# A change to a kernel

A Trainium2 kernel in raw Bass. Each change is traced through the code before it is run; then its result is given, and at the end why.

## The inputs

From the reference program:

~~~python
D_MODEL = 1024
BATCH = 1
SEQ = 512
DEPTH = 1
HEAD_DIM = 64
N_ATTN_HEADS = 8
N_KV_GROUPS = 2
HEADS_PER_GROUP = N_ATTN_HEADS // N_KV_GROUPS
ATTN_WIDTH = N_ATTN_HEADS * HEAD_DIM
CONV_WIDTH = D_MODEL - ATTN_WIDTH
KV_WIDTH = N_KV_GROUPS * HEAD_DIM
N_BRANCH = 3
CMP_BLOCK = 32
CMP_STRIDE = 16
CMP_HIDDEN = 4 * HEAD_DIM
SEL_BLOCK = 64
SEL_TOPK = 16
WINDOW = 512
Q_BLOCK = 128
CONV_K = 3
D_FF = 4 * D_MODEL
IN_WIDTH = ATTN_WIDTH + 6 * KV_WIDTH + N_BRANCH * N_ATTN_HEADS + 3 * CONV_WIDTH
EPS = 1e-6
NEG = -1e30
FORCE_BONUS = 1e4
CHUNK = 64
N_MOD = 6
M_HEADS = 4
M_QK_DIM = 128
M_V_DIM = 256
M_QK_WIDTH = M_HEADS * M_QK_DIM
M_V_WIDTH = M_HEADS * M_V_DIM
CONV_WIDTH_2 = 4
A_HEADS = 8
Q_LORA = 384
KV_LORA = 256
QK_NOPE = 128
QK_ROPE = 64
V_HEAD = 128
A_V_WIDTH = A_HEADS * V_HEAD
ROPE_THETA = 10000.0
N_BRANCHES = 2
IN_SIZES = (M_QK_WIDTH, M_QK_WIDTH, M_V_WIDTH, M_V_WIDTH, M_HEADS, M_HEADS,
            Q_LORA, KV_LORA, QK_ROPE, N_BRANCHES * D_MODEL)
def setup_inputs(seed=0):
    out = dict(first_inputs(seed))
    for name, value in second_inputs(seed + 1).items():
        if name != "x":
            out[name + "_2"] = value
    return out
def setup_inputs(seed=0):
    import zlib
    import numpy as np
    out = dict(_drawn_inputs(seed))
    spreads = {}
    factors = {'g_q': 7.37,
     'g_k': 8.0,
     'b_cmp1': 8.0,
     'b_cmp2': 7.417,
     'g_out': 3.832,
     'g_ffn_norm': 3.667,
     'mod_b_2': 4.92,
     'norm1_g_2': 8.0,
     'conv_w_2': 2.841,
     'conv_b_2': 200.0,
     'igate_b_2': 200.0,
     'fgate_b_2': 7.639,
     'q_norm_g_2': 8.0,
     'kv_norm_g_2': 8.0,
     'w_uq_2': 4.741,
     'norm2_g_2': 7.352,
     'b_group_2': 7.872,
     'b_router_2': 26.764,
     'final_norm_g_2': 21.048}
    for name, (base, spread) in spreads.items():
        noise = np.random.default_rng([zlib.crc32(name.encode()), seed]).standard_normal(out[name].shape)
        drawn = base * np.exp(spread * noise) if base else spread * noise
        out[name] = __import__('jax').numpy.asarray(drawn.astype(out[name].dtype))
    for name, factor in factors.items():
        out[name] = (out[name] * factor).astype(out[name].dtype)
    return out
~~~

## The kernel

This version passes the check below. Parts that the changes do not touch are left out, as marked.

~~~python
from contextlib import ExitStack
import concourse.bass as bass
import numpy as np
from concourse import mybir
F32 = mybir.dt.float32
F32R = mybir.dt.float32r
I32 = mybir.dt.int32
ALU = mybir.AluOpType
ACT = mybir.ActivationFunctionType
AX = mybir.AxisListType
P = 128
T = 512
D = 1024
NT = T // P
KT = D // P
PC = 256
PIECE = KT * PC
# ... lines 18 to 43 left out
NSLOT = 7
# ... lines 45 to 51 stand in the diff
            + [(n, j) for j in range(4) for n in ("ga", "ba")]
# ... lines 53 to 69 left out
PAR = columns([("g_mix", 8), ("g_ffn", 8), ("g_out", 8), ("g_q", 1), ("g_k", 3), ("b_cmp1", 4), ("pe", 32),
# ... lines 71 to 74 left out
SMW = columns([("gl", KT * 24)])
SMW2 = columns([("if", KT * 8), ("gr", KT * 36)])
# ... lines 77 to 79 left out
CMP_LAG = 4
# ... lines 81 to 89 stand in the diff
    g += [(("q", j), t, "a") for j in range(2) for t in range(2)]
# ... lines 91 to 102 stand in the diff
    g += [("wo", i, "v") for i in range(4, 16)]
    g += [("h1", f, "v") for f in range(KT)]
    m = 0
    for r in range(FQ):
# ... lines 107 to 111 left out
        for j in range(4):
            if j % 2:
                g += [("down", (r * 2 + j // 2) * 4 + t, "v") for t in range(NT)]
# ... lines 115 to 127 stand in the diff
    g += [("c3", t, "a") for t in range(6)]
# ... lines 129 to 156 left out
    where, before, last, ring = [], [], {}, 0
    for n, (what, i, _) in enumerate(GROUPS):
        if what in ATTENTION_BANKS:
# ... lines 160 to 178 left out
        elif k in ("hc", "cg", "bg"):
# ... lines 180 to 184 left out
        elif k in ("om", "vm", "wout"):
# ... lines 186 to 190 left out
        elif k in ("c3", "gm", "bm", "ga", "ba"):
# ... lines 192 to 196 left out
        elif k in ("qr", "kn", "va"):
# ... lines 198 to 205 left out
def build(nc, x, wp, par_d, con_d, smw_d, bias_d, par2_d, smw2_d, tab2_d, tab3_d, wexp, out):
    with ExitStack() as ctx:
# ... lines 208 to 210 left out
        def S(name):
            if name not in sems:
                sems[name] = ctx.enter_context(nc.semaphore(name))
            return sems[name]
        X = sb("X", NT * D)
        raw = sb("raw", 2 * PIECE)
        par = sb("par", PAR["_"][1])
        con = sb("con", CON["_"][1])
        smh, sml = sb("smh", SMW2["_"][1], F32R), sb("sml", SMW2["_"][1], F32R)
# ... lines 220 to 236 left out
        smw = arena[:, 0:SMW["_"][1]]
        smw2 = arena[:, 0:SMW2["_"][1]]
        x_spill = nc.dram_tensor("x_spill", (P, NT * D), F32).ap()
        Xv = X[:, :].rearrange("p (t n) -> p t n", t=NT)
        def AR(a, n):
            return arena[:, a:a + n]
        def cols(t, table, name):
            a, b = table[name]
            return t[:, a:b]
# ... lines 246 to 250 left out
        cmpm = AR(5120, 128).rearrange("p (q i) -> p q i", q=NT)
# ... lines 252 to 258 stand in the diff
        csv, cpv = gu_y[:, 2048:3072], gu_y[:, 3072:4096]
# ... lines 260 to 285 left out
        hraw = AR(12416, 4096).rearrange("p (t n) -> p t n", t=NT)
        blkh = Yh[:, 2048:4032].rearrange("p (c k n) -> p c k n", c=2, k=16)
        blkl = Yl[:, 0:1984].rearrange("p (c k n) -> p c k n", c=2, k=16)
        Hhv, Hlv = (t[:, :].rearrange("p (k n) -> p k n", k=KT) for t in (Hh, Hl))
# ... lines 290 to 299 left out
        ss = small(NT)
        ms = small(NT)
        rstd = small(NT)
# ... lines 303 to 305 left out
        gates = small(96).rearrange("p (t n) -> p t n", t=NT)
# ... lines 307 to 317 left out
        modv = modc.rearrange("p (m k) -> p m k", m=6)
        nst[0] = 64
        ss2, ms2, rstd2 = small(NT), small(NT), small(NT)
        aff1, aff2, shift_neg = small(KT), small(KT), small(KT)
# ... lines 322 to 336 left out
        hraw2 = AR(8192, 4096).rearrange("p (t n) -> p t n", t=NT)
        qkT = AR(0, 4096).rearrange("p (f n) -> p f n", f=8)
        To = AR(4096, 4096).rearrange("p (t n) -> p t n", t=NT)
# ... lines 340 to 346 left out
        htmp = AR(17536, 1024).rearrange("p (r n) -> p r n", r=2)
        causal = AR(17924, 512)
        vm = Xv
# ... lines 350 to 364 left out
        va = Xv
# ... lines 366 to 429 left out
        SA = [ctx.enter_context(nc.psum_tensor(f"SA{i}", [P, 512], F32)) for i in range(2)]
# ... lines 431 to 433 left out
        TABLES = dict(smw=16, bias=32, second_tables=64, causal=80, cos=96, chunk=112, tab3=128, final_g=144)
        SPL = {p: n for n, p in enumerate(split_pieces())}
        ORDER = all_pieces()
        def wait_group(eng, what, i):
            eng.wait_ge(S("group_filled"), GIDX[what, i] + 1)
            return BANKS[WHERE[GIDX[what, i]]]
        def free_group(ins, what, i):
            ins.then_inc(S("bank_freed_" + GROUPS[GIDX[what, i]][2]), 1)
        def wait_freed(eng, what, i):
            e, n = freed_count(GIDX[what, i])
            eng.wait_ge(S("bank_freed_" + e), n)
# ... lines 445 to 448 left out
        def split_pair(s):
            if s == THIRD:
                return third[:, 0:PIECE], third[:, PIECE:2 * PIECE]
            a = ((s + (s > THIRD)) % 2) * PIECE
            return wh[:, a:a + PIECE], wl[:, a:a + PIECE]
# ... lines 454 to 488 left out
        def _(sp):
            def expert_gu(b):
# ... lines 491 to 502 stand in the diff
# ... lines 503 to 506 left out
                elif SPL[p] >= 2:
                    sp.wait_ge(S("low_split"), SPL[p] - 1)
                if p == ("ga", 2):
# ... lines 510 to 512 left out
# ... lines 513 to 529 stand in the diff
                    wait_freed(sp, "bm", 7)
                    sp.wait_ge(S("kr_normed"), 1)
                    sp.dma_start(AR(12288, 256), tab2_d[:, 0:256]).then_inc(S("tables_loaded"), 16)
                if p == ("va",):
                    wait_group(sp, "krT", 0)
                    wait_group(sp, "cT2", 4)
                    sp.dma_start(chunk, tab2_d[:, 768:1280]).then_inc(S("tables_loaded"), 16)
# ... lines 537 to 604 left out
        def _(pool):
            c = [0]
            def own(ins):
                c[0] += 1
                ins.then_inc(S("pool_step"), 1)
                pool.wait_ge(S("pool_step"), c[0])
            def low(p):
                s = SPL[p]
                pool.wait_ge(S("high_split"), s + 1)
                whole, (high, low_) = wait_raw(pool, p), split_pair(s)
                high = high.bitcast(F32)
                for q in range(4):
                    part = slice(q * (PIECE // 4), (q + 1) * (PIECE // 4))
# ... lines 618 to 636 stand in the diff
            for j in range(2):
# ... lines 638 to 640 left out
                pool.tensor_tensor(rq, mq, mhalf.unsqueeze(2).to_broadcast([P, NT, 4]), ALU.pow).then_inc(S("rstd_q"), 1)
# ... lines 642 to 649 left out
            rstd_of(rqk[:, 0:4], msqk[:, 0:4], ssqk[:, 0:4], NT, 512).then_inc(S("rstd_attn"), 1)
            low(sp_list[16])
            wait_freed(pool, "csq", 0)
            rstd_of(rqk[:, 4:8], msqk[:, 4:8], ssqk[:, 4:8], NT, 512).then_inc(S("rstd_conv"), 1)
            for p in sp_list[17:20]:
# ... lines 655 to 672 stand in the diff
            for p in sp_list[NB1:NC3]:
# ... lines 674 to 678 left out
# ... lines 679 to 686 stand in the diff
# ... lines 687 to 726 left out
        def _(act):
            c = [0]
            def own(ins):
                c[0] += 1
                ins.then_inc(S("act_step"), 1)
                act.wait_ge(S("act_step"), c[0])
            sp_list = split_pieces()
            def high(s):
                if s >= len(sp_list):
                    return
                if s >= 2 and s != THIRD:
                    wait_used(act, sp_list[held_until(s)])
# ... lines 739 to 770 stand in the diff
                for t in range(2):
# ... lines 772 to 779 left out
                    if s == 2 and t == 0:
                        wait_freed(act, "cT", 3)
                        for cc in range(2):
# ... lines 783 to 792 stand in the diff
# ... lines 793 to 796 left out
            def keys_high(c4):
                b = wait_group(act, "kT", c4)
                act.activation(kTh[:, c4, :], b[:, :], ACT.Copy, scale=cols(par, PAR, "g_k")[:, 1 + c4 // 2:2 + c4 // 2]).then_inc(S("heads_high"), 1)
# ... lines 800 to 808 left out
# ... lines 809 to 814 stand in the diff
# ... lines 815 to 817 left out
                act.activation(SP[:, u % 2, 0:nk], SP[:, u % 2, 0:nk], ACT.Exp, scale=-1.0, bias=nmax[:, u % 2:u % 2 + 1],
                               accum_out=rsum[:, ((u // 8) % 2) * 8 + h:((u // 8) % 2) * 8 + h + 1]).then_inc(S("probs_ready"), 1)
            for t in range(len(units) + 3):
# ... lines 821 to 824 left out
# ... lines 825 to 830 stand in the diff
# ... lines 831 to 860 left out
            for r in range(FQ):
                for j in range(4):
                    high(s)
                    s += 1
                    for f in range(2):
# ... lines 866 to 873 left out
                        act.activation(Yhv[:, 2 * j + f, :], frelu[:, i % 2, :], ACT.Square).then_inc(S("ffn_high"), 1)
                for j in range(4):
                    high(s)
# ... lines 877 to 919 stand in the diff
                    s += 1
                b = wait_group(act, "qk", i)
# ... lines 922 to 926 left out
                if i >= 1:
                    act.wait_ge(S("conv2_done"), i)
                    act.activation(cth[:, (i - 1) % 2, :], cacc[:, (i - 1) % 2, :], ACT.Tanh, scale=0.5).then_inc(S("conv2_tanh"), 1)
# ... lines 930 to 932 left out
            act.activation(cth[:, 1, :], cacc[:, 1, :], ACT.Tanh, scale=0.5).then_inc(S("conv2_tanh"), 1)
# ... lines 934 to 942 stand in the diff
                s += 1
                half = j // 2
                for t in range(NT if j % 2 else 0):
                    b = wait_group(act, "vm", 4 * half + t)
# ... lines 947 to 1052 left out
            for t in range(2):
                act.activation(xn[:, t, :], Xv[:, t, :], ACT.Square, accum_out=ss2[:, t:t + 1])
            for n in range(5):
# ... lines 1056 to 1062 stand in the diff
            act.activation(gex, gsh, ACT.Exp).then_inc(S("group_exp"), 1)
# ... lines 1064 to 1090 left out
            for t in range(NT):
# ... lines 1092 to 1095 left out
                else:
                    act.wait_ge(S("x_final"), 2 if t else 1)
                    act.activation(r12[:, t, 0, :], Xv[:, t, :], ACT.Square, accum_out=ssf[:, t:t + 1]).then_inc(S("ss_f"), 1)
        @block.vector
        def _(dve):
            c = [0]
            def own(ins):
                c[0] += 1
# ... lines 1104 to 1120 stand in the diff
                    dve.wait_ge(S(what + "_high"), f + 1)
                    free_group(dve.scalar_tensor_tensor(dst[:, f, :], b[:, :], scale[:, f:f + 1], high[:, f, :].bitcast(F32),
                                                        ALU.mult, ALU.subtract), what, f)
            def low(s):
                p = split_pieces()[s]
                dve.wait_ge(S("high_split"), s + 1)
                whole, (high, low_) = wait_raw(dve, p), split_pair(s)
                high = high.bitcast(F32)
                for q in range(4):
                    part = slice(q * (PIECE // 4), (q + 1) * (PIECE // 4))
                    if q == 3:
# ... lines 1132 to 1142 stand in the diff
            ins.then_inc(S("cdup_ready"), 1)
            pe = cols(par, PAR, "pe").rearrange("p (c b a) -> p c b a", c=2, b=2)
# ... lines 1145 to 1196 left out
                    free_group(dve.tensor_copy(half, b[0:62, 0:256]), "cmp1", i)
                else:
                    free_group(dve.tensor_tensor(half, half, b[0:62, 0:256], ALU.add), "cmp1", i)
# ... lines 1200 to 1306 left out
            def copied(u):
# ... lines 1308 to 1311 left out
                    dve.wait_ge(S("values_summed"), u - 1)
                dve.tensor_copy(PTs[:, u % 2, 0:nk], PB[u % 2][:, 0:nk]).then_inc(S("pt_copied"), 1)
            def weighted(v):
                ty, q = divmod(v, NT)
                own(dve.reciprocal(ncoef, rsum[:, (v % 2) * 8:(v % 2) * 8 + 8]))
                own(dve.tensor_tensor(ncoef, ncoef, gates[:, q, 1 + ty:24:3], ALU.mult))
                dve.wait_ge(S("values_summed"), 8 * v + 8)
# ... lines 1319 to 1403 left out
            for r in range(FQ):
# ... lines 1405 to 1416 left out
                for j in range(4):
# ... lines 1418 to 1420 left out
                    if (r, j) == (FQ - 1, 3):
                        dve.wait_ge(S("ffn_high"), 32)
                        own(dve.memset(xpad, 0.0))
                        dve.wait_ge(S("tables_loaded"), TABLES["second_tables"])
                        wait_freed(dve, "mod", MOD_PIECES - 1)
                        own(dve.tensor_scalar(shift_neg, modv[:, 0, :], -1.0, None, ALU.mult))
                        own(dve.scalar_tensor_tensor(aff1, modv[:, 1, :], 1.0, cols(par, PAR2, "g_1"), ALU.add, ALU.mult))
# ... lines 1428 to 1473 stand in the diff
# ... lines 1474 to 1686 left out
            def first_of(dst, key, x, n):
# ... lines 1688 to 1694 stand in the diff
            for h, bank in enumerate((SA[0], b)):
# ... lines 1696 to 1837 left out
        def _(pe):
# ... lines 1839 to 1852 left out
            def weights(p):
                s = SPL[p]
                pe.wait_ge(S("low_split"), s + 1)
                return split_pair(s)
            def split3(out, lhs, rhs, first, last):
                (ah, al), (bh, bl) = lhs, rhs
# ... lines 1859 to 1870 stand in the diff
                        bank = group(what, i0 + t)
                    else:
                        assert GIDX[what, i0 + t] == done[0]
                        done[0] += 1
                        bank = BANKS[WHERE[GIDX[what, i0 + t]]]
                    for kk in range(4):
                        k = 4 * part + kk
                        if ready is not None and t == 0:
                            pe.wait_ge(S("ffn_sq"), ready + k + 1)
                        ins = split3(bank[:, :], (h[:, k, t * P:(t + 1) * P], l[:, k, t * P:(t + 1) * P]), (a[:, kk, :], b[:, kk, :]),
# ... lines 1881 to 1894 stand in the diff
            def transposes(what, i, srcs, width=P, parts=P):
                bank = group(what, i)
                for j, s in enumerate(srcs):
# ... lines 1898 to 1907 stand in the diff
                for k in range(KT):
                    if source is not None:
                        wait_freed(pe, source, k)
                    ins = split3(bank[0:n, :], (a[:, k, :], b[:, k, :]), (Hhv[:, k, :], Hlv[:, k, :]), k == 0, k == KT - 1)
                filled(ins)
            def narrow_turned(what, src, n):
                wait_freed(pe, what, 0)
                bank = group(what + "T", 0)
# ... lines 1916 to 1924 stand in the diff
# ... lines 1925 to 1957 left out
# ... lines 1958 to 1963 stand in the diff
            w2 = cols(par, PAR, "w_cmp2").rearrange("p (c f d) -> p c f d", c=2, f=2)
# ... lines 1965 to 2047 left out
                    filled(ins)
            for t in range(len(units) + 3):
                if t < len(units):
                    scores(t)
# ... lines 2052 to 2057 stand in the diff
                    values(t - 2)
# ... lines 2059 to 2082 left out
            for r in range(FQ):
# ... lines 2084 to 2096 left out
                for j in range(4):
                    wide_rows("down", ("down", r, j), (r * 2 + j // 2) * 4, j % 2, act=(Yhv, Ylv), ready=8 * r if j < 2 else None)
# ... lines 2099 to 2116 stand in the diff
                n = len(kts)
                a, b = (w[:, 0:n * ncols].rearrange("p (k n) -> p k n", n=ncols) for w in weights(p))
                for f in range(ng):
                    bank = group(what, i0 + f)
                    for kk, k in enumerate(kts):
# ... lines 2122 to 2128 stand in the diff
                    narrow_turned("if", if_rows, 8)
                    bank = group("lb", 0)
                    for k in range(KT):
# ... lines 2132 to 2138 stand in the diff
# ... lines 2139 to 2452 left out
    first = {"kcvc": 512, "ksvs": 768, "kwvw": 1024}
# ... lines 2454 to 2459 left out
        half, part = divmod(p[-1], 2)
# ... lines 2461 to 2491 left out
    par = [_col(inp[n][0]) for n in ("g_mix_norm", "g_ffn_norm", "g_out")]
# ... lines 2493 to 2517 left out
    bias = [a.reshape(P, -1) for a in (alibi, cmpb, seen)]
# ... lines 2519 to 2523 left out
    par, par2 = _parameters(inputs)
    con, bias, tab2 = _constants()
# ... lines 2526 to 2549 left out
~~~

## The check

Each version is built for the chip and then run in the instruction-level simulator with its race detector on. The run must end, and the outputs must be finite and agree with the reference within bounds. A version can fail by a data race, a semaphore race, a deadlock, NaN or inf, wrong values, a read of memory that it has not written, or a refusal by the build. The simulator fills memory that was never written with NaN and refuses most reads of bytes that still belong to an earlier tile. The race detector takes semaphore waits and drains, with what follows from them, as order. Queue order serves between TensorE's matmuls and transposes, except in the row-tile case below; on another engine it does not order a compute instruction's write after an earlier compute instruction's read, whatever the distance. It also counts as data races, when nothing orders them, two engines on one PSUM bank and 32-partition quadrant, reads included; two matmuls from different row tiles of one tiling mode into one bank and quadrant; and two Pool instructions in which different Q7 cores both read or both write the same 16 partitions, the cores being counted from each operand's start partition. A wait on an engine's compute instruction covers its earlier compute instructions. Most reads of SBUF or PSUM bytes last written under another tensor's name are refused, padding included.

## Change 1, to the kernel above

~~~diff
--- before.py
+++ after.py
@@ -45,7 +45,7 @@
 WS = 4
 CQ, CKV = 384, 256
 def mixer_pieces():
-    return ([("om", j) for j in range(2)] + [("qk", j) for j in range(4)] + [("om", j) for j in (2, 3)] + [("vm", j) for j in range(4)]
+    return ([("qk", j) for j in range(4)] + [("om", j) for j in range(4)] + [("vm", j) for j in range(4)]
             + [("c3", j) for j in range(3)]
             + [(n, j) for j in range(4) for n in ("gm", "bm")]
             + [("qn", 0), ("qn", 1), ("qr",), ("va",), ("kn",)]
@@ -81,9 +81,8 @@
 CMP_STEPS = {0: (("cmpk", 0), ("cmpv", 0)), 4: (("cmpkT", 0),), 8: (("cS", 0), ("cS", 1)), 12: (("cP", 0), ("cP", 1)),
              16: (("cO", 0), ("cO", 1)), 20: (("cO", 2), ("cO", 3))}
 def plan_groups():
-    g = [("h0", f, "v") for f in range(KT)]
-    g += [("gl", 0, "a")]
-    g += [("kcvc", t, "a") for t in range(2)] + [("glT", 0, "a")]
+    g = [("h0", i, "v") for i in range(2 * NT)]
+    g += [("kcvc", t, "a") for t in range(2)]
     for t in range(2):
         g += [("ksvs", t, "a"), ("cT", 2 * t, "v"), ("cT", 2 * t + 1, "v")]
     g += [("kwvw", t, "a") for t in range(2)]
@@ -91,12 +90,14 @@
     g += [("cmp1", 0, "v"), ("kT", 0, "v"), ("kT", 1, "v"), ("cmp1", 1, "v"), ("kT", 2, "v"), ("kT", 3, "v")]
     g += [("cmp1", 2, "v"), ("cmpT", 0, "v")]
     g += [("qT", h, "v") for h in range(4)]
-    g += [("cmp1", 3, "v"), ("cmpT", 1, "v")]
+    g += [("cmp1", 3, "v"), ("gl", 0, "a"), ("cmpT", 1, "v")]
     g += [("qT", h, "v") for h in range(4, NH)]
     for n in range(12):
         g += [(w, i, "v") for w, i in CMP_STEPS.get(4 * n - CMP_LAG, ())]
         i, k = divmod(n, 6)
         g += [(("hc", "cg", "bg")[k // 2], 2 * i + k % 2, "a" if k < 2 else "v")]
+        if n == 0:
+            g += [("glT", 0, "a")]
     g += [("aT", f, "v") for f in range(4)]
     g += [("wo", i, "v") for i in range(4)]
     g += [("csq", 0, "v")]
@@ -115,13 +116,12 @@
             if m < MOD_PIECES:
                 g += [("mod", m, "v")]
                 m += 1
-    g += [("h2", i, "va"[i // NT]) for i in range(2 * NT)]
-    g += [("om", t, "a") for t in range(4)]
+    g += [("h2", f, "v") for f in range(KT)]
     g += [("if", 0, "v")]
     g += [("qk", f, "a") for f in range(2)]
     g += [("ifT", 0, "v"), ("lb", 0, "v")]
     g += [("qk", f, "a") for f in range(2, 8)]
-    g += [("om", t, "a") for t in range(4, 8)]
+    g += [("om", t, "a") for t in range(8)]
     g += [("cum", 0, "v")]
     g += [("crow", h, "v") for h in range(MH)]
     g += [("vm", t, "a") for t in range(8)]
@@ -252,7 +252,8 @@
         Zq = AR(5248, 2048).rearrange("p (t n) -> p t n", t=NT)
         Oat = Zq
         Zk = AR(7296, 2048).rearrange("p (t n) -> p t n", t=NT)
-        gl_rows = AR(10368, 512)[0:24, :]
+        gl_rows = AR(18048, 512)[0:24, :]
+        h_scaled = AR(256, 4096).rearrange("p (i f n) -> p i f n", i=2 * NT, f=4)
         if_rows = AR(17536, 512)[0:8, :]
         Zv = AR(9344, 1024).rearrange("p (t s n) -> p t s n", t=NT, s=2)
         cpre = AR(16512, 512)[0:62, :]
@@ -491,12 +492,14 @@
                 sp.dma_start(wgu[b % NSLOT], wexp[b, :, 0:2 * PIECE]).then_inc(S(f"gu_loaded{b % NSLOT}"), 16)
             def expert_dn(b):
                 sp.dma_start(wdn[b % NSLOT], wexp[b, :, 2 * PIECE:WE]).then_inc(S(f"down_loaded{b % NSLOT}"), 16)
-            for t in range(NT):
+            def x_tile(t):
                 sp.dma_start(Xv[:, t:t + 1, :], x.rearrange("(t p) n -> p t n", p=P)[:, t:t + 1, :]).then_inc(S(f"tile_loaded{t}"), 16)
             sp.dma_start(con[:, :], con_d).then_inc(S("con_loaded"), 16)
+            x_tile(0)
+            x_tile(1)
             sp.dma_start(par[:, :], par_d).then_inc(S("par_loaded"), 16)
-            sp.wait_ge(S(f"tile_loaded{NT - 1}"), 16)
-            sp.dma_start(smw, smw_d).then_inc(S("tables_loaded"), 16)
+            x_tile(2)
+            x_tile(3)
             for n, p in enumerate(ORDER):
                 if p[0] == "mod":
                     if p[1] == 0:
@@ -513,17 +516,18 @@
                     expert_dn(0)
                 slot, loaded, _ = raw_slot(p)
                 sp.dma_start(slot, wp[n]).then_inc(loaded, 16)
-                if p == ("om", 0):
+                if n == 0:
+                    sp.dma_start(smw, smw_d).then_inc(S("tables_loaded"), 16)
+                if p == ("qk", 0):
                     wait_freed(sp, "mod", MOD_PIECES - 1)
                     wait_group(sp, "down", 0)
                     sp.dma_start(par[:, 0:PAR2["_"][1]], par2_d).then_inc(S("tables_loaded"), 16)
                     sp.dma_start(smw2, smw2_d).then_inc(S("tables_loaded"), 16)
-                if p == ("qk", 0):
-                    sp.wait_ge(S("act_scaled"), 2)
-                    sp.wait_ge(S("dve_scaled"), 2)
+                if p == ("om", 0):
+                    sp.wait_ge(S("rows_normed"), NT)
                     sp.dma_start(x_spill, X[:, :]).then_inc(S("x_spilled"), 16)
                 if p == ("vm", 0):
-                    sp.wait_ge(S("h2_low"), 2 * NT)
+                    wait_freed(sp, "h2", KT - 1)
                     sp.wait_ge(S("qk_done"), 8)
                     sp.dma_start(causal, tab2_d[:, 256:768]).then_inc(S("tables_loaded"), 16)
                 if p == ("qr",):
@@ -618,19 +622,22 @@
                     if q == 3 and s - 1 in VECTOR_LOWS:
                         pool.wait_ge(S("low_split"), s)
                     ins = pool.tensor_tensor(low_[:, part], whole[:, part], high[:, part], ALU.subtract)
+                    if s == 0 and q < 3:
+                        ins.then_inc(S("first_low"), 1)
                 ins.then_inc(S("low_split"), 1)
             def rstd_of(dst, tmp, src, n, width):
                 own(pool.tensor_scalar(tmp, src, 1.0 / width, EPS, ALU.mult, ALU.add))
                 return pool.tensor_tensor(dst, tmp, mhalf.to_broadcast([P, n]), ALU.pow)
             sp_list = split_pieces()
             pool.wait_ge(S("con_loaded"), 16)
-            pool.wait_ge(S("ss_x"), 1)
-            pool.wait_ge(S("ss_last"), 1)
-            rstd_of(rstd, ms, ss, NT, D).then_inc(S("rstd_x"), 1)
-            pool.wait_ge(S("smh_done"), 1)
-            pool.tensor_tensor(sml[:, 0:SMW["_"][1]], smw, smh[:, 0:SMW["_"][1]].bitcast(F32), ALU.subtract).then_inc(S("sml_done"), 1)
-            for p in sp_list[:5]:
+            for t in range(NT):
+                pool.wait_ge(S("x_squared"), t + 1)
+                rstd_of(rstd[:, t:t + 1], ms[:, t:t + 1], ss[:, t:t + 1], 1, D).then_inc(S("x_rstd"), 1)
+            for n, p in enumerate(sp_list[:5]):
                 low(p)
+                if n == 2:
+                    pool.wait_ge(S("smh_done"), 1)
+                    pool.tensor_tensor(sml[:, 0:SMW["_"][1]], smw, smh[:, 0:SMW["_"][1]].bitcast(F32), ALU.subtract).then_inc(S("sml_done"), 1)
             pool.wait_ge(S("ss_k"), 1)
             rstd_of(rqk[:, 0:16], msqk[:, 0:16], ssqk[:, 0:16], 16, HD).then_inc(S("rstd_k"), 1)
             low(sp_list[6])
@@ -655,18 +662,16 @@
                 low(p)
             for p in sp_list[20:23]:
                 low(p)
-            pool.wait_ge(S("ss_x"), 2)
-            pool.wait_ge(S("ss_last"), 2)
+            pool.wait_ge(S("ss_x"), 1)
+            pool.wait_ge(S("ss_last"), 1)
             rstd_of(rstd, ms, ss, NT, D).then_inc(S("rstd_x"), 1)
             NB1 = len(first_pieces()) + len(ffn_pieces())
             for p in sp_list[23:NB1]:
                 low(p)
-            for t in range(NT):
-                if t < NT - 1:
-                    pool.wait_ge(S("ss_x"), t + 3)
-                else:
-                    pool.wait_ge(S("ss_last"), 3)
-                rstd_of(rstd2[:, t:t + 1], ms2[:, t:t + 1], ss2[:, t:t + 1], 1, D).then_inc(S("rstd_x"), 1)
+            pool.wait_ge(S("ss_x"), 2)
+            rstd_of(rstd2[:, 0:3], ms2[:, 0:3], ss2[:, 0:3], 3, D).then_inc(S("rstd_x"), 1)
+            pool.wait_ge(S("ss_last"), 2)
+            rstd_of(rstd2[:, 3:4], ms2[:, 3:4], ss2[:, 3:4], 1, D).then_inc(S("rstd_x"), 1)
             pool.wait_ge(S("smh_done"), 2)
             pool.tensor_tensor(sml[:, 0:SMW2["gr"][0]], smw2[:, 0:SMW2["gr"][0]], smh[:, 0:SMW2["gr"][0]].bitcast(F32), ALU.subtract).then_inc(S("sml_done"), 1)
             NC3 = NB1 + 15
@@ -679,8 +684,8 @@
             pool.tensor_tensor(rsc, msc, mhalf.to_broadcast([P, 8]), ALU.pow).then_inc(S("rstd_c"), 1)
             for p in sp_list[NC3 + 1:]:
                 low(p)
-            pool.wait_ge(S("ss_x"), 6)
-            pool.wait_ge(S("ss_last"), 4)
+            pool.wait_ge(S("ss_x"), 3)
+            pool.wait_ge(S("ss_last"), 3)
             rstd_of(rstd2, ms2, ss2, NT, D).then_inc(S("rstd_x"), 1)
             pool.wait_ge(S("slot_idx_ready"), 1)
             pool.wait_ge(S("xn_stored"), 16)
@@ -739,32 +744,35 @@
                 act.activation(split_pair(s)[0], wait_raw(act, sp_list[s]), ACT.Copy).then_inc(S("high_split"), 1)
             def squares(n, junk, sums, updates):
                 for t in range(NT - 1):
-                    if n == 0:
-                        act.wait_ge(S(f"tile_loaded{t}"), 16)
-                    elif t % 2 == 0:
+                    if t % 2 == 0:
                         wait_freed(act, *updates[t // 2])
                     ins = act.activation(junk[:, t, :], Xv[:, t, :], ACT.Square, accum_out=sums[:, t:t + 1])
                 ins.then_inc(S("ss_x"), 1)
             def norm_rows(n, dst, factor):
-                act.wait_ge(S("rstd_x"), n + 1)
+                act.wait_ge(S("rstd_x"), n)
                 for t in (1, 2):
                     act.activation(dst[:, t, :], Xv[:, t, :], ACT.Copy, scale=factor[:, t:t + 1]).then_inc(S("rows_normed"), 1)
             def transposed_high(what, n, dst, scale):
                 for f in range(n):
                     b = wait_group(act, what, f)
                     act.activation(dst[:, f, :], b[:, :], ACT.Copy, scale=scale[:, f:f + 1]).then_inc(S(what + "_high"), 1)
-            squares(0, hraw, ss, None)
+            def tile_high(i):
+                t, half = divmod(i, 2)
+                wait_freed(act, "h0", i)
+                act.activation(Hhv[:, 4 * half:4 * half + 4, t * P:(t + 1) * P], h_scaled[:, i], ACT.Copy).then_inc(S("h0_high"), 1)
+            for t in range(NT):
+                act.wait_ge(S(f"tile_loaded{t}"), 16)
+                act.activation(hraw[:, t, :], Xv[:, t, :], ACT.Square, accum_out=ss[:, t:t + 1]).then_inc(S("x_squared"), 1)
+            for i in range(4):
+                tile_high(i)
+            high(0)
+            for i in range(4, 2 * NT):
+                tile_high(i)
+            high(1)
+            act.wait_ge(S("tables_loaded"), TABLES["smw"])
+            act.activation(smh[:, 0:SMW["_"][1]], smw, ACT.Copy).then_inc(S("smh_done"), 1)
             act.wait_ge(S("par_loaded"), 16)
             act.activation(cond_t, cols(par, PAR, "c"), ACT.Tanh, scale=0.5).then_inc(S("cond_tanh"), 1)
-            norm_rows(0, hraw, rstd)
-            act.wait_ge(S("tables_loaded"), TABLES["smw"])
-            act.activation(smh[:, 0:SMW["_"][1]], smw, ACT.Copy).then_inc(S("smh_done"), 1)
-            high(0)
-            act.wait_ge(S("par_loaded"), 16)
-            transposed_high("h0", KT, Hhv, cols(par, PAR, "g_mix"))
-            high(1)
-            b = wait_group(act, "gl", 0)
-            free_group(act.activation(gl_rows, b[0:24, :], ACT.Copy), "gl", 0)
             for s, what in enumerate(("kcvc", "ksvs", "kwvw")):
                 if s:
                     high(s + 1)
@@ -783,10 +791,6 @@
                             ins = act.activation(Yh[:, 2048:4032].rearrange("p (c k g i) -> p c k g i", c=2, k=16, g=2)[:, cc],
                                                  AR(14464, 1984).rearrange("p (c g k i) -> p c k g i", c=2, g=2, k=16)[:, cc], ACT.Copy)
                         ins.then_inc(S("blk_high"), 1)
-                if s == 0:
-                    b = wait_group(act, "glT", 0)
-                    own(act.activation(gates, b[:, 0:96].rearrange("p (t n) -> p t n", t=NT), ACT.Tanh, scale=0.5))
-                    free_group(act.activation(gates, gates, ACT.Copy, scale=0.5, bias=0.5), "glT", 0)
             high(4)
             high(5)
             for j in range(2):
@@ -809,6 +813,8 @@
             for h in range(4):
                 queries_high(h)
             high(9)
+            b = wait_group(act, "gl", 0)
+            free_group(act.activation(gl_rows, b[0:24, :], ACT.Copy), "gl", 0)
             for h in range(4, NH):
                 queries_high(h)
             def unit(u):
@@ -825,6 +831,10 @@
                 if t == 0:
                     act.wait_ge(S("gelu_in"), 1)
                     act.activation(gth, gin, ACT.Tanh, scale=0.7978845608028654).then_inc(S("gelu_tanh"), 1)
+                if t == 2:
+                    b = wait_group(act, "glT", 0)
+                    own(act.activation(gates, b[:, 0:96].rearrange("p (t n) -> p t n", t=NT), ACT.Tanh, scale=0.5))
+                    free_group(act.activation(gates, gates, ACT.Copy, scale=0.5, bias=0.5), "glT", 0)
                 if t == 4 + CMP_LAG:
                     b = wait_group(act, "cmpkT", 0)
                     act.activation(kcTh, b[:, 0:64].rearrange("p (g i) -> p g i", g=2), ACT.Copy, scale=cols(par, PAR, "g_k")[:, 0:1]).then_inc(S("heads_high"), 1)
@@ -877,43 +887,20 @@
                     s += 1
             NB1 = len(first_pieces()) + len(ffn_pieces())
             assert s == NB1 + 1
-            for t in range(NT - 1):
-                wait_freed(act, "down", 28 + t)
-                act.activation(hraw2[:, t, :], Xv[:, t, :], ACT.Square, accum_out=ss2[:, t:t + 1]).then_inc(S("ss_x"), 1)
-            for t in (1, 2):
-                act.wait_ge(S("rstd_x"), t + 3)
-                act.activation(hraw2[:, t, :], Xv[:, t, :], ACT.Copy, scale=rstd2[:, t:t + 1]).then_inc(S("act_scaled"), 1)
+            squares(2, hraw2, ss2, [("down", 29), ("down", 30)])
+            norm_rows(2, hraw2, rstd2)
             act.wait_ge(S("tables_loaded"), TABLES["second_tables"])
             act.activation(smh[:, 0:SMW2["gr"][0]], smw2[:, 0:SMW2["gr"][0]], ACT.Copy).then_inc(S("smh_done"), 1)
-            def lower_high(t):
-                wait_freed(act, "h2", t)
-                act.activation(Hhv[:, 0:4, t * P:(t + 1) * P], htmp[:, 0, :].rearrange("p (f n) -> p f n", f=4), ACT.Copy).then_inc(S("h2_high"), 1)
-            def upper_high(t):
-                b = wait_group(act, "h2", NT + t)
-                if t:
-                    act.wait_ge(S("h2_low"), NT + t)
-                for f in range(4):
-                    ins = act.activation(htmp[:, 1, f * P:(f + 1) * P], b[:, f * P:(f + 1) * P], ACT.Identity,
-                                         scale=aff1[:, 4 + f:5 + f], bias=modv[:, 0, 4 + f:5 + f])
-                free_group(ins, "h2", NT + t)
-                wait_freed(act, "h2", NT + t)
-                act.activation(Hhv[:, 4:8, t * P:(t + 1) * P], htmp[:, 1, :].rearrange("p (f n) -> p f n", f=4), ACT.Copy).then_inc(S("h2_high"), 1)
-            def gate_rows(half):
-                for t in range(NT):
-                    b = wait_group(act, "om", 4 * half + t)
-                    free_group(act.activation(To[:, t, half * 512:(half + 1) * 512], b[:, :], ACT.Tanh, scale=0.5), "om", 4 * half + t)
             act.wait_ge(S("aff_ready"), 1)
-            lower_high(0)
-            lower_high(1)
-            high(s)
-            s += 1
-            lower_high(2)
-            lower_high(3)
-            for t in range(NT):
-                upper_high(t)
-            high(s)
-            s += 1
-            gate_rows(0)
+            for f in range(KT):
+                b = wait_group(act, "h2", f)
+                ins = act.activation(Hhv[:, f, :], b[:, :], ACT.Identity, scale=aff1[:, f:f + 1], bias=modv[:, 0, f:f + 1])
+                if f % 2:
+                    own(ins)
+                    if f >= 3:
+                        wait_freed(act, "h2", f - 2)
+                    ins = act.activation(htmp[:, 1, :], Hhv[:, f, :].bitcast(F32), ACT.Identity, bias=shift_neg[:, f:f + 1])
+                ins.then_inc(S("h2_high"), 1)
             for i in range(8):
                 if i % 2 == 0:
                     high(s)
@@ -934,9 +921,14 @@
             act.wait_ge(S("fabs_ready"), 1)
             own(act.activation(flog, fabs, ACT.Exp, scale=-1.0))
             act.activation(flog, flog, ACT.Ln, bias=1.0).then_inc(S("flog_ready"), 1)
-            high(s)
-            s += 1
-            gate_rows(1)
+            for j in range(4):
+                if j:
+                    high(s)
+                    s += 1
+                half = j // 2
+                for t in range(NT if j % 2 else 0):
+                    b = wait_group(act, "om", 4 * half + t)
+                    free_group(act.activation(To[:, t, half * 512:(half + 1) * 512], b[:, :], ACT.Tanh, scale=0.5), "om", 4 * half + t)
             act.wait_ge(S("x_spilled"), 16)
             for j in range(4):
                 high(s)
@@ -1056,7 +1048,7 @@
                 turned(n)
             act.activation(xn[:, 2, :], Xv[:, 2, :], ACT.Square, accum_out=ss2[:, 2:3]).then_inc(S("ss_x"), 1)
             turned(6)
-            act.wait_ge(S("rstd_x"), 7)
+            act.wait_ge(S("rstd_x"), 4)
             for t in range(NT):
                 act.activation(xn[:, t, :], Xv[:, t, :], ACT.Copy, scale=rstd2[:, t:t + 1]).then_inc(S("rows_normed"), 1)
             act.wait_ge(S("group_shifted"), 1)
@@ -1104,17 +1096,9 @@
                 ins.then_inc(S("dve_step"), 1)
                 dve.wait_ge(S("dve_step"), c[0])
             def square_last(dst, sums, *update):
-                if update:
-                    wait_freed(dve, *update)
-                else:
-                    for t in (0, NT - 1):
-                        dve.wait_ge(S(f"tile_loaded{t}"), 16)
+                wait_freed(dve, *update)
                 dve.tensor_tensor_reduce(dst[:, NT - 1, :], Xv[:, NT - 1, :], Xv[:, NT - 1, :], 1.0, 0.0, ALU.mult, ALU.add,
                                          sums[:, NT - 1:NT]).then_inc(S("ss_last"), 1)
-            def norm_rows(n, dst, factor):
-                dve.wait_ge(S("rstd_x"), n + 1)
-                for t in (0, 3):
-                    dve.tensor_scalar(dst[:, t, :], Xv[:, t, :], factor[:, t:t + 1], None, ALU.mult).then_inc(S("rows_normed"), 1)
             def transposed_low(what, n, dst, high, scale):
                 for f in range(n):
                     b = wait_group(dve, what, f)
@@ -1132,11 +1116,34 @@
                         dve.wait_ge(S("low_split"), s)
                     ins = dve.tensor_tensor(low_[:, part], whole[:, part], high[:, part], ALU.subtract)
                 ins.then_inc(S("low_split"), 1)
-            square_last(hraw, ss)
-            norm_rows(0, hraw, rstd)
+            def row_scaled(t):
+                dve.wait_ge(S("x_rstd"), t + 1)
+                dve.tensor_scalar(hraw[:, t, :], Xv[:, t, :], rstd[:, t:t + 1], None, ALU.mult).then_inc(S("x_scaled"), 1)
+            def tile_whole(t):
+                for i in (2 * t, 2 * t + 1):
+                    b = wait_group(dve, "h0", i)
+                    g_mix = cols(par, PAR, "g_mix")[:, 4 * (i % 2):4 * (i % 2) + 4]
+                    free_group(dve.tensor_tensor(h_scaled[:, i], b[:, :].rearrange("p (f n) -> p f n", f=4),
+                                                 g_mix.unsqueeze(2).to_broadcast([P, 4, P]), ALU.mult), "h0", i)
+            def tile_low(t):
+                for i in (2 * t, 2 * t + 1):
+                    dve.wait_ge(S("h0_high"), i + 1)
+                    fs, ts = slice(4 * (i % 2), 4 * (i % 2) + 4), slice(t * P, (t + 1) * P)
+                    dve.tensor_tensor(Hlv[:, fs, ts], h_scaled[:, i], Hhv[:, fs, ts].bitcast(F32), ALU.subtract).then_inc(S("h0_low"), 1)
+            row_scaled(0)
+            row_scaled(1)
             dve.wait_ge(S("con_loaded"), 16)
             dve.wait_ge(S("par_loaded"), 16)
-            transposed_low("h0", KT, Hlv, Hhv, cols(par, PAR, "g_mix"))
+            tile_whole(0)
+            row_scaled(2)
+            tile_whole(1)
+            tile_low(0)
+            row_scaled(3)
+            tile_whole(2)
+            tile_low(1)
+            tile_whole(3)
+            tile_low(2)
+            tile_low(3)
             wait_freed(dve, "kcvc", 1)
             for u in range(2):
                 ins = dve.tensor_copy(cdup[:, :, :, u, :], Zk[:, :, 0:256].rearrange("p t (c d) -> p t c d", c=4))
@@ -1428,46 +1435,33 @@
                         dve.scalar_tensor_tensor(aff2, modv[:, 4, :], 1.0, cols(par, PAR2, "g_2"), ALU.add, ALU.mult).then_inc(S("aff_ready"), 1)
                         dve.wait_ge(S("aff_ready"), 1)
                     if r == j == 0:
-                        dve.wait_ge(S("rstd_x"), 2)
+                        dve.wait_ge(S("rstd_x"), 1)
                         own(dve.tensor_tensor(ms, rstd, rstd, ALU.mult))
                     for t in range(NT if j % 2 else 0):
                         i = (r * 2 + half) * 4 + t
                         xt = Xv[:, t, half * 512:(half + 1) * 512]
                         b = wait_group(dve, "down", i)
                         free_group(dve.scalar_tensor_tensor(xt, b[:, :], ms[:, t:t + 1], xt, ALU.mult, ALU.add), "down", i)
-                        if i == 30:
-                            dve.wait_ge(S("rstd_x"), 3)
-                            dve.tensor_scalar(hraw2[:, 0, :], Xv[:, 0, :], rstd2[:, 0:1], None, ALU.mult).then_inc(S("dve_scaled"), 1)
                     if m < MOD_PIECES:
                         mod_cols(m)
                         m += 1
-            def lower_whole(t):
-                b = wait_group(dve, "h2", t)
-                if t:
-                    dve.wait_ge(S("h2_low"), t)
-                for f in range(4):
-                    ins = dve.tensor_scalar(htmp[:, 0, f * P:(f + 1) * P], b[:, f * P:(f + 1) * P], aff1[:, f:f + 1], modv[:, 0, f:f + 1], ALU.mult, ALU.add)
-                free_group(ins, "h2", t)
-            def half_low(half, t):
-                dve.wait_ge(S("h2_high"), NT * half + t + 1)
-                fs, ts = slice(4 * half, 4 * half + 4), slice(t * P, (t + 1) * P)
-                dve.tensor_tensor(Hlv[:, fs, ts], htmp[:, half, :].rearrange("p (f n) -> p f n", f=4), Hhv[:, fs, ts].bitcast(F32),
-                                  ALU.subtract).then_inc(S("h2_low"), 1)
-            def tile_scaled(t):
-                dve.wait_ge(S("rstd_x"), t + 3)
-                dve.tensor_scalar(hraw2[:, t, :], Xv[:, t, :], rstd2[:, t:t + 1], None, ALU.mult).then_inc(S("dve_scaled"), 1)
-            lower_whole(0)
             square_last(hraw2, ss2, "down", 31)
-            half_low(0, 0)
-            lower_whole(1)
-            tile_scaled(3)
-            half_low(0, 1)
-            for t in (2, 3):
-                lower_whole(t)
-                half_low(0, t)
-            for t in range(NT):
-                half_low(1, t)
-            wait_freed(dve, "h2", 2 * NT - 1)
+            dve.wait_ge(S("rstd_x"), 2)
+            dve.tensor_scalar(hraw2[:, 0, :], Xv[:, 0, :], rstd2[:, 0:1], None, ALU.mult).then_inc(S("rows_normed"), 1)
+            dve.wait_ge(S("rstd_x"), 3)
+            dve.tensor_scalar(hraw2[:, 3, :], Xv[:, 3, :], rstd2[:, 3:4], None, ALU.mult).then_inc(S("rows_normed"), 1)
+            for f in range(KT):
+                b = wait_group(dve, "h2", f)
+                dve.wait_ge(S("h2_high"), f + 1)
+                if f % 2:
+                    ins = dve.scalar_tensor_tensor(Hlv[:, f, :], b[:, :], aff1[:, f:f + 1], htmp[:, 1, :], ALU.mult, ALU.subtract)
+                else:
+                    if f >= 2:
+                        wait_freed(dve, "h2", f - 2)
+                    own(dve.tensor_scalar(htmp[:, 0, :], b[:, :], aff1[:, f:f + 1], modv[:, 0, f:f + 1], ALU.mult, ALU.add))
+                    ins = dve.tensor_tensor(Hlv[:, f, :], htmp[:, 0, :], Hhv[:, f, :].bitcast(F32), ALU.subtract)
+                free_group(ins, "h2", f)
+            wait_freed(dve, "h2", KT - 1)
             b = wait_group(dve, "if", 0)
             free_group(dve.tensor_copy(if_rows, b[0:8, :]), "if", 0)
             b = wait_group(dve, "ifT", 0)
@@ -1688,7 +1682,7 @@
                 own(dve.scalar_tensor_tensor(key, x, 0.0, dec[:, 32 - n:32].unsqueeze(1).to_broadcast([P, NT, n]), ALU.is_ge, ALU.mult))
                 own(dve.tensor_reduce(km.unsqueeze(2), key, AX.X, ALU.max))
                 own(dve.tensor_tensor(dst, key, bc(km, n), ALU.is_equal))
-            dve.wait_ge(S("rstd_x"), 7)
+            dve.wait_ge(S("rstd_x"), 4)
             b = wait_group(dve, "gr", 0)
             free_group(dve.tensor_copy(gr_rows[0:100, :], b[0:100, 0:256]), "gr", 0)
             b = wait_group(dve, "grT", 0)
@@ -1859,12 +1853,10 @@
                 pe.matmul(out, ah, bh, start=first, stop=False)
                 pe.matmul(out, ah, bl, start=False, stop=False)
                 return pe.matmul(out, al, bh, start=False, stop=last)
-            def wide_rows(what, p, i0, part, act=None, ready=None, whole=False, before=None):
+            def wide_rows(what, p, i0, part, act=None, ready=None, whole=False):
                 h, l = act or (Hhv, Hlv)
                 a, b = (w.rearrange("p (k n) -> p k n", n=512) for w in weights(p))
                 for t in range(NT):
-                    if before is not None:
-                        before(t)
                     if part == 0 and not whole:
                         bank = opened(what, i0 + t)
                     elif whole:
@@ -1881,14 +1873,18 @@
                                      kk == 0 and (whole or part == 0), kk == 3 and (whole or part == 1))
                     if whole or part == 1:
                         filled(ins)
-            def rows(what, p, act=None, kts=range(KT), names=None, tps=range(2)):
+            def rows(what, p, act=None, kts=range(KT), names=None, tps=range(2), first=False):
                 h, l = act or (Hhv, Hlv)
-                a, b = (w.rearrange("p (k n) -> p k n", n=PC) for w in weights(p))
+                a, b = (w.rearrange("p (k n) -> p k n", n=PC) for w in (split_pair(SPL[p]) if first else weights(p)))
                 for tp in tps:
                     bank = group(what, names[tp] if names else tp)
                     for j in range(2):
                         t = 2 * tp + j
                         for k in kts:
+                            if first and k % 4 == 0:
+                                pe.wait_ge(S("h0_low"), 2 * t + 1 + k // 4)
+                            if first and t == 0 and k % 2 == 0:
+                                pe.wait_ge(*((S("first_low"), k // 2 + 1) if k < 6 else (S("low_split"), 1)))
                             ins = split3(bank[:, j * PC:(j + 1) * PC], (h[:, k, t * P:(t + 1) * P], l[:, k, t * P:(t + 1) * P]),
                                          (a[:, k, :], b[:, k, :]), k == kts[0], k == kts[-1])
                     filled(ins)
@@ -1898,10 +1894,10 @@
                     ins = pe.transpose(bank[:, j * width:(j + 1) * width] if parts == P else bank[:, j * parts:(j + 1) * parts], s, ident[0:parts, 0:parts])
                 filled(ins)
             pe.wait_ge(S("con_loaded"), 16)
-            pe.wait_ge(S("rows_normed"), NT)
-            for f in range(KT):
-                transposes("h0", f, [hraw[:, t, f * P:(f + 1) * P] for t in range(NT)])
-            pe.wait_ge(S("sml_done"), 1)
+            for t in range(NT):
+                pe.wait_ge(S("x_scaled"), t + 1)
+                for half in range(2):
+                    transposes("h0", 2 * t + half, [hraw[:, t, (4 * half + f) * P:(4 * half + f + 1) * P] for f in range(4)])
             def narrow(what, lo, n, source):
                 bank = group(what, 0)
                 a, b = (w[:, lo:lo + KT * n].rearrange("p (k n) -> p k n", k=KT) for w in (smh, sml))
@@ -1916,9 +1912,7 @@
                 for t in range(NT):
                     ins = pe.transpose(bank[:, t * n:(t + 1) * n], src[:, t * P:(t + 1) * P], ident[0:n, 0:n])
                 filled(ins)
-            narrow("gl", 0, 24, "h0")
-            rows("kcvc", ("kcvc",))
-            narrow_turned("gl", gl_rows, 24)
+            rows("kcvc", ("kcvc",), first=True)
             for tp in range(2):
                 rows("ksvs", ("ksvs",), tps=(tp,))
                 pe.wait_ge(S("cdup_ready"), 1)
@@ -1958,6 +1952,8 @@
             cmp_turned(0)
             queries_turned(0)
             cmp_first(3)
+            pe.wait_ge(S("sml_done"), 1)
+            narrow("gl", 0, 24, None)
             cmp_turned(1)
             queries_turned(1)
             wait_freed(pe, "kT", 3)
@@ -2052,6 +2048,8 @@
                 cmp_step(t - CMP_LAG)
                 if t < 48:
                     conv_quarter(t)
+                if t == 1:
+                    narrow_turned("gl", gl_rows, 24)
                 if 0 <= t - 1 < len(units):
                     turned(t - 1)
                 if 0 <= t - 2 < len(units):
@@ -2099,18 +2097,9 @@
                     if m < MOD_PIECES:
                         mod_piece(m)
                         m += 1
-            def tile_turned(half, t):
-                pe.wait_ge(*((S("dve_scaled"), 1), (S("act_scaled"), 1), (S("act_scaled"), 2), (S("dve_scaled"), 2))[t])
-                transposes("h2", NT * half + t, [hraw2[:, t, (4 * half + f) * P:(4 * half + f + 1) * P] for f in range(4)])
-            def between(t):
-                for n in ((), (3,), (4, 5), (6, 7))[t]:
-                    tile_turned(*divmod(n, NT))
-                pe.wait_ge(S("h2_low"), t + 1)
-            for t in range(3):
-                tile_turned(0, t)
-            wide_rows("om", ("om", 0), 0, 0, before=between)
-            pe.wait_ge(S("h2_low"), 2 * NT)
-            wide_rows("om", ("om", 1), 0, 1)
+            pe.wait_ge(S("rows_normed"), NT)
+            for f in range(KT):
+                transposes("h2", f, [hraw2[:, t, f * P:(f + 1) * P] for t in range(NT)])
             pe.wait_ge(S("sml_done"), 2)
             def features(what, p, i0, ng=2, act=None, kts=range(KT), ncols=PC):
                 h, l = act or (Hhv, Hlv)
@@ -2122,7 +2111,7 @@
                         ins = split3(bank[:, :], (a[:, kk, f * P:(f + 1) * P], b[:, kk, f * P:(f + 1) * P]), (h[:, k, :], l[:, k, :]),
                                      kk == 0, kk == n - 1)
                     filled(ins)
-            narrow("if", SMW2["if"][0], 8, None)
+            narrow("if", SMW2["if"][0], 8, "h2")
             for j in range(4):
                 features("qk", ("qk", j), 2 * j)
                 if j == 0:
@@ -2132,7 +2121,7 @@
                         ins = pe.matmul(bank[:, 0:36], modv[:, 3, k:k + 1].to_broadcast([P, P]),
                                         smw2[:, SMW2["gr"][0] + 36 * k:SMW2["gr"][0] + 36 * k + 36], start=k == 0, stop=k == KT - 1)
                     filled(ins)
-            for j in (2, 3):
+            for j in range(4):
                 wide_rows("om", ("om", j), 4 * (j // 2), j % 2)
             pe.wait_ge(S("lf_ready"), 1)
             tri = cols(con, CON, "tri")
~~~

### Trace

1. Hunks, in order.
 - `mixer_pieces`: qk pieces now precede om.
 - `plan_groups`: `h0` is eight (tile, half) groups; `gl` moves after `cmp1` 3, and `glT` after the first `hc`. `h2` is eight "v" groups; `om` is eight groups after qk.
 - Views: `gl_rows` at arena 18048, new `h_scaled` at 256..4352.
 - SP: tile loads split, `smw` after piece 0, par2/smw2 at `("qk", 0)`, spill at `("om", 0)`.
 - Pool: `first_low`, per-tile `x_rstd`, `sml` after low 2, renumbered `ss_x`, `ss_last`, `rstd_x`.
 - ACT: `tile_high`, later gl/glT, simpler h2, om loop.
 - DVE: `row_scaled`, `tile_whole`, `tile_low`, simpler h2.
 - PE: `rows(first=True)`, transposes per tile, moved `narrow`, h2 and om order.

2. First norm, trip t=0. ACT waits `tile_loaded0`, squares into `hraw[:, 0]`, increments `x_squared` to 1. Pool waits 1, computes `rstd[:, 0:1]`, `x_rstd` to 1. DVE `row_scaled(0)` waits 1 and overwrites `hraw[:, 0]`. The chain ACT, Pool, DVE orders both the write over the junk and the read of X. At t=3 every count is 4. PE waits `x_scaled` t+1 and `con_loaded`, then transposes four 128-column blocks into one 512-column bank. Closed.

3. Shapes and legality. `h_scaled` is 8*4*128 = 4096 columns. `tile_whole` multiplies one PSUM bank by a broadcast SBUF `g_mix`: one PSUM input, as the Trainium skill's PSUM page allows. `i % 2` picks g_mix columns 0..3 or 4..7, which matches `half` in `2 * t + half`. The output is SBUF. `par_loaded` is awaited beforehand.

4. Does same-engine order on DVE suffice for `tile_low`, which reads what `tile_whole` wrote? The Trainium skill's VectorE page says a same-engine read after write is not safe by itself. Here `tile_low` waits `h0_high` i+1; ACT incremented it after `wait_freed(act, "h0", i)`, which DVE's own write raised. So the write is covered. `Hhv` is covered by the same wait.

5. Deadlock among the tiles? DVE order is scaled 0,1; whole 0; scaled 2; whole 1; low 0; scaled 3; whole 2; low 1; whole 3; low 2; low 3. `tile_whole(2)` needs groups 4,5, whose input is scaled 2, already issued. `tile_low(1)` needs ACT trips 2,3, before `high(0)`. `tile_low(2)` needs ACT trips 4,5, after `high(0)`, which waits only for a raw piece. PE bank reuse needs DVE frees, which are issued in group order. No cycle.

6. `rows("kcvc", first=True)`. Pool's q covers 512 columns, two k of width 256. PE waits at k=0,2,4 for `first_low` 1,2,3 and at k=6 for `low_split` 1, and the fourth quarter raises `low_split`. High data is ordered through Pool's `high_split` wait. For t, k=0 waits `h0_low` 2t+1 and k=4 waits 2t+2; at t=3 these are 7 and 8. `tile_low` increments in that order. Closed.

7. `smw` and `h_scaled`. `smw` occupies 0..192, below 256, so they are disjoint. ACT waits the table before writing `smh`; Pool waits `smh_done`. Pool's `sml` follows low(2), which needs `high_split` 3; ACT issues that after its kcvc groups, hence after PE used `h0_low` 8. So a later overwrite of the region gated on `sml_done` would also follow the last `h_scaled` read. The bias DMA's gate and destination are left out.

8. Moved `gl`. Plan: `cmp1` 3, `gl`, `cmpT` 1. PE: `cmp_first(3)`, wait `sml_done`, `narrow("gl", 0, 24, None)`, `cmp_turned(1)`. The orders agree. With source None, Hh and Hl are covered by PE's own earlier `h0_low` 8. ACT copies `gl` after queries 0..3 and `high(9)`. `narrow_turned` waits `wait_freed(pe, "gl", 0)`, so `gl_rows` rows 0..23 are written before the read. What else uses arena 18048..18560 in that phase is not printed, apart from later `htmp` and `causal`.

9. `glT` inside the conv group. Conv has 12 groups over 48 quarters, so `hc` 0 appears to span t=0..3, while PE fills `glT` at t=1. With `hc` at index g and `glT` at g+1, can a wait be met by the wrong fill? ACT's `glT` wait needs g+2, reached only when both are filled, so gates are safe. An `hc` wait at g+1 could be met early by `glT`; it matters only if `hc` is read before ACT's t==2 block. `hc` is ACT-owned, and that reader is left out; a reader later than t==2 is ordered by the g+2 wait.

10. Does that g+2 wait hang? PE reaches `conv_quarter(3)` after finishing t=2, whose `turned(1)` needs unit 1's probabilities. That holds if ACT issues unit t at or before its trip t; the printed block at t==2 follows the left-out lines 821-824. No printed cycle. Frees: `glT` may be freed before `hc`, so an `hc` bank waiter could be met early, though PE's `turned` waits on later `probs_ready` cover ACT's earlier instructions. The bank that `glT` receives during attention is decided in left-out lines and stays a risk.

11. Gates readers: `weighted(0)` waits `values_summed` 8, which depends on ACT's units beyond t=2, so gates are written before. Closed.

12. Counters. `ss_x`: FFN 1, h2 2, final 3; `ss_last` 1,2,3. `rstd_x`: FFN 1, h2 2 and 3, final 4. Waits read 1; 2 and 3; 4. `rows_normed`: two ACT plus two DVE make 4 for h2, then final 5..8. All agree.

13. h2. `squares(2)` waits down 29 and 30, covering tiles 0,1 and 2; DVE does tile 3 after 31. For even f DVE waits `h2_high` f+1, fills `htmp[0]`, subtracts Hh. For odd f ACT writes Hh, waits for its own step, then `htmp[1]` = Hh - shift; DVE gives b*aff - htmp, the right low part. At f=3 ACT waits free of h2 1 before reusing `htmp[1]`; at f=2 DVE waits free of 0. DVE reads each bank only after ACT's `h2_high`, so no PSUM collision. `narrow("if", ..., "h2")` waits each k. `shift_neg` precedes `aff_ready`.

14. Piece order. ACT enters at NB1+1: qk1, qk2, qk3, om0 in the qk loop, then om1..om3, and vm0 at NB1+8. It matches the new list. PE runs qk, then om 0..3; plan has `om` 0..7 after qk. SP's spill waits `rows_normed` 4, after the final X update; par2 and smw2 still load at the first mixer piece. `causal` at 17924 waits the last h2 free. Closed.

15. Weighing: every printed chain closes. The riskiest new access is `glT` at t==1 amid `hc` 0; the gates read is closed by `wait_group(act, "glT", 0)` at g+2. What remains is unseen placement: the bank of `glT`, the arena at 18048 and the bias gate. A pass is forecast; a data race would be the likeliest alternative.

Verdict before the run: it passes the check (chance of passing: 70 in 100).

### Result

The version failed with a data race.

~~~text
PsumBankConflict: PSUM bank conflict (core 0): PE WRITE(G2) and the earlier Activation READ(G2) both use PSUM bank 2, partitions 0-31, and nothing orders them: the earlier instruction is Activation instruction #63 and engine PE is only synchronized with Activation instructions through #61.
Prior Instruction I-1842 : ACT Activation wait:S[group_filled]>=42 out=[dt.float32@arena_set+10368:[[18560, 128], [1, 512]]] in=[dt.float32@G2_set:[[512, 128], [1, 512]], 0, 1, 0] func=ActivationFunctionType.Copy  update:S[bank_freed_a]++1
Current Instruction I-7234 :  PE Matmult wait:S[bank_freed_a]>=12 out=[dt.float32@G2_set:[[512, 31], [1, 64]]] in=[dt.float32@par_set+204:[[516, 128], [1, 64]], dt.float32@gu_z_set+2172:[[4096, 128], [1, 31]]] start_tensor_calc=True stop_tensor_calc=False tile_size=(128, 32) tile_position=(0, 0) 
~~~

## Trying a fix

Step 10 raises this early release but sets it aside. PE's write of `cmpv` into G2 waits for `bank_freed_a` 12; Activation #63, which reads G2 after `group_filled` 42, is `hc` 0, plan index 41. In the plan the "a" releases are ten before `gl` 11, `hc` 0 12, `glT` 13. ACT frees `glT` in its t == 2 block, before that copy, so `glT` supplies 12 and PE is ordered only through #61. The added `if n == 0` placement after `hc` sets it off. Fills likely cross too: `glT` at t == 1, `hc` at quarter 3. Plan, fill and release must agree. Planning and filling `glT` before `hc` 0 opens does this; moving only ACT's block would leave the fills crossed.

~~~diff
--- before.py
+++ after.py
@@ -96,7 +96,7 @@
         g += [(w, i, "v") for w, i in CMP_STEPS.get(4 * n - CMP_LAG, ())]
         i, k = divmod(n, 6)
-        g += [(("hc", "cg", "bg")[k // 2], 2 * i + k % 2, "a" if k < 2 else "v")]
         if n == 0:
             g += [("glT", 0, "a")]
+        g += [(("hc", "cg", "bg")[k // 2], 2 * i + k % 2, "a" if k < 2 else "v")]
     g += [("aT", f, "v") for f in range(4)]
     g += [("wo", i, "v") for i in range(4)]
@@ -2047,8 +2047,8 @@
                     scores(t)
                 cmp_step(t - CMP_LAG)
+                if t == 0:
+                    narrow_turned("gl", gl_rows, 24)
                 if t < 48:
                     conv_quarter(t)
-                if t == 1:
-                    narrow_turned("gl", gl_rows, 24)
                 if 0 <= t - 1 < len(units):
                     turned(t - 1)
~~~

`glT` becomes index 41 with release 12, and `hc` 0 index 42 with release 13, the order in which PE fills and ACT frees them. A later user of either bank then counts the right read. PE waits for the `gl` copy at t == 0, which ACT issues before its last queries, so no cycle is seen. The left-out bank choice may shift, and a later fault may have been hidden; a pass remains likelier. Chance of passing: 79 in 100.

The patched version passed the check.

The run confirms that putting `glT` before `hc` 0 in both plan and PE cures the fault; the patched version was not run on a chip. Naming the writer `cmpv` is an inference: `CMP_STEPS` entry 0 also holds `cmpk`. The crossing of the fills rests on left-out lines, and neither hunk was tested alone. The patch gives up the two `conv_quarter` calls that PE could issue ahead of `narrow_turned`.

## Why change 1 failed

The deciding rule, from the code: `freed_count` turns a group's place in the plan into a count, so without other ordering a wait for n on `bank_freed_a` covers the group planned as release n only if ACT frees that group no later than its n-th release. Freeing in plan order ensures this. Before the change, `glT` followed `kcvc` in the plan and in ACT's order.

A chip is exposed too: the PSUM page of the Trainium skill says colliding accesses raise an error and readers mostly get wrong data. The write could also replace `hc` 0 before it is read.

The trace in hindsight. Step 10 closed the early release with `turned` and `probs_ready`, assuming that those waits precede the waiter. In the printed PE loop, `cmp_step(t - CMP_LAG)` stands before `turned(t - 1)`; at t=4, the first trip in which `cmp_step` has work, the last `turned` done is `turned(2)`. Step 9 had already inferred that `hc` 0 fills in trips 0 to 3, which made a read of it by ACT before the `glT` block unlikely. Counting the "a" groups would then have exposed the wrong release. Step 15 repeats the error by resting on the `group_filled` side alone.

Step 11 is also false as argued: in `weighted`, the read of `gates[:, q, 1 + ty:24:3]` comes before `dve.wait_ge(S("values_summed"), 8 * v + 8)`, so that wait cannot order it. The patched version passed with this read as it was, so the check found it ordered by something else, likely an earlier wait of DVE in left-out lines.

To carry over. When a change moves one group in a plan whose bank frees are counted per engine, list that engine's frees in execution order beside the plan, and check which increment meets the next waiter on each bank.
